# Starting values and wait targets of three vector-engine semaphores, in the FFN up-projection and the attention passes

A Trainium2 kernel in raw Bass, reviewed for correctness before it was run.

## The reference

~~~python
import jax
import jax.numpy as jnp
from jax import lax
import numpy as np
D_MODEL = 1024
BATCH = 1
SEQ = 512
DEPTH = 2
HEAD_DIM = 64
D_MIX = D_MODEL
N_MIX_HEADS = D_MIX // HEAD_DIM
NSA_HEADS = 8
NSA_GROUPS = 2
NSA_HPG = NSA_HEADS // NSA_GROUPS
NSA_WIDTH = NSA_HEADS * HEAD_DIM
NSA_KV_WIDTH = NSA_GROUPS * HEAD_DIM
CMP_BLOCK = 32
CMP_STRIDE = 16
CMP_HIDDEN = 256
SEL_BLOCK = 64
SEL_TOPK = 16
SEL_LOCAL = 2
SEL_Q_BLOCK = 64
WINDOW = 512
WIN_Q_BLOCK = 128
FORCE_BONUS = 1.0e4
LRU_BLOCKS = 4
LRU_WIDTH = LRU_BLOCKS * HEAD_DIM
LRU_BW = LRU_WIDTH // LRU_BLOCKS
CONV_WIDTH = 4
LRU_C = 8.0
ML_HEADS = 4
ML_WIDTH = ML_HEADS * HEAD_DIM
ML_CHUNK = 64
D_FF = 2816
EPS = 1e-6
NEG = -1e30
IN_SPLITS = (NSA_WIDTH,
             NSA_KV_WIDTH, NSA_KV_WIDTH,
             NSA_KV_WIDTH, NSA_KV_WIDTH,
             NSA_KV_WIDTH, NSA_KV_WIDTH,
             NSA_HEADS * 3,
             LRU_WIDTH, LRU_WIDTH,
             ML_WIDTH, ML_WIDTH, ML_WIDTH,
             ML_HEADS, ML_HEADS,
             ML_WIDTH)
D_IN = sum(IN_SPLITS)
IN_SPLIT_POINTS = tuple(int(c) for c in np.cumsum(IN_SPLITS)[:-1])
kernel_name = 'hymba_nsa_rglru_mlstm_macaron'
def rms_norm(x, g):
    xf = x.astype(jnp.float32)
    y = xf * lax.rsqrt(jnp.mean(xf * xf, axis=-1, keepdims=True) + EPS)
    return (y * g.astype(jnp.float32)).astype(x.dtype)
def swiglu(x, w1, w3, w2):
    return (jax.nn.silu(x @ w1) * (x @ w3)) @ w2
def masked_softmax(s, mask):
    s = jnp.where(mask, s.astype(jnp.float32), NEG)
    p = jax.nn.softmax(s, axis=-1)
    return jnp.where(mask, p, 0.0)
def alibi_slopes(n_heads):
    return jnp.asarray(2.0 ** (-8.0 * np.arange(1, n_heads + 1) / n_heads), dtype=jnp.float32)
def compress_blocks(z, blk_idx, pos, w1, w2):
    B = z.shape[0]
    n_cmp = blk_idx.shape[0]
    blocks = jnp.transpose(z[:, blk_idx], (0, 1, 3, 2, 4)) + pos
    flat = blocks.reshape(B, n_cmp, NSA_GROUPS, CMP_BLOCK * HEAD_DIM)
    return jax.nn.silu(flat @ w1) @ w2
def nsa_mixer(q, k_cmp, v_cmp, k_slc, v_slc, k_win, v_win, gate_logits,
              pos_k, w1_k, w2_k, pos_v, w1_v, w2_v):
    B, S = q.shape[0], q.shape[1]
    G, R, dh = NSA_GROUPS, NSA_HPG, HEAD_DIM
    slopes = alibi_slopes(NSA_HEADS).reshape(G, R)
    qg = (q * dh ** -0.5).reshape(B, S, G, R, dh)
    t = jnp.arange(S)
    n_cmp = (S - CMP_BLOCK) // CMP_STRIDE + 1
    cmp_start = np.arange(n_cmp) * CMP_STRIDE
    cmp_end = cmp_start + CMP_BLOCK - 1
    blk_idx = cmp_start[:, None] + np.arange(CMP_BLOCK)[None, :]
    kc = compress_blocks(k_cmp, blk_idx, pos_k, w1_k, w2_k)
    vc = compress_blocks(v_cmp, blk_idx, pos_v, w1_v, w2_v)
    dist_c = t[:, None] - cmp_end[None, :]
    s_c = jnp.einsum('bsgrd,bngd->bgrsn', qg, kc) - slopes[:, :, None, None] * dist_c
    p_c = masked_softmax(s_c, dist_c >= 0)
    o_c = jnp.einsum('bgrsn,bngd->bsgrd', p_c.astype(vc.dtype), vc).reshape(B, S, NSA_HEADS, dh)
    n_slc = S // SEL_BLOCK
    n_sel = min(SEL_TOPK, n_slc)
    slc_start = np.arange(n_slc) * SEL_BLOCK
    overlap = ((cmp_start[:, None] <= slc_start[None, :] + SEL_BLOCK - 1)
               & (cmp_end[:, None] >= slc_start[None, :])).astype(np.float32)
    imp = jnp.einsum('bgrsn,nj->bgsj', p_c, jnp.asarray(overlap))
    cur = t // SEL_BLOCK
    j = jnp.arange(n_slc)
    valid = j[None, :] <= cur[:, None]
    forced = valid & ((j[None, :] == 0) | (j[None, :] > cur[:, None] - SEL_LOCAL))
    score = jnp.where(valid, imp + jnp.where(forced, FORCE_BONUS, 0.0), NEG)
    _, sel_idx = lax.top_k(score, n_sel)
    kb = jnp.transpose(k_slc.reshape(B, n_slc, SEL_BLOCK, G, dh), (0, 3, 1, 2, 4))
    vb = jnp.transpose(v_slc.reshape(B, n_slc, SEL_BLOCK, G, dh), (0, 3, 1, 2, 4))
    nqc = S // SEL_Q_BLOCK
    n_keys = n_sel * SEL_BLOCK
    q_ch = jnp.transpose(qg.reshape(B, nqc, SEL_Q_BLOCK, G, R, dh), (1, 0, 2, 3, 4, 5))
    i_ch = jnp.transpose(sel_idx.reshape(B, G, nqc, SEL_Q_BLOCK, n_sel), (2, 0, 1, 3, 4))
    t_ch = t.reshape(nqc, SEL_Q_BLOCK)
    gather = jax.vmap(jax.vmap(lambda blocks, ids: blocks[ids]))
    def sel_chunk(args):
        qc, ic, tc = args
        kg = gather(kb, ic).reshape(B, G, SEL_Q_BLOCK, n_keys, dh)
        vg = gather(vb, ic).reshape(B, G, SEL_Q_BLOCK, n_keys, dh)
        kpos = (ic[..., None] * SEL_BLOCK + jnp.arange(SEL_BLOCK)).reshape(B, G, SEL_Q_BLOCK, n_keys)
        dist = tc[None, None, :, None] - kpos
        s = jnp.einsum('bqgrd,bgqkd->bgrqk', qc, kg) - slopes[None, :, :, None, None] * dist[:, :, None]
        p = masked_softmax(s, (dist >= 0)[:, :, None])
        return jnp.einsum('bgrqk,bgqkd->bqgrd', p.astype(vg.dtype), vg)
    o_s = lax.map(sel_chunk, (q_ch, i_ch, t_ch))
    o_s = jnp.transpose(o_s, (1, 0, 2, 3, 4, 5)).reshape(B, S, NSA_HEADS, dh)
    nqb = S // WIN_Q_BLOCK
    span = WINDOW + WIN_Q_BLOCK
    win_idx = np.arange(nqb)[:, None] * WIN_Q_BLOCK + np.arange(span)[None, :]
    pad = ((0, 0), (WINDOW, 0), (0, 0), (0, 0))
    kw = jnp.pad(k_win, pad)[:, win_idx]
    vw = jnp.pad(v_win, pad)[:, win_idx]
    kpos_w = win_idx - WINDOW
    dist_w = t.reshape(nqb, WIN_Q_BLOCK)[:, :, None] - kpos_w[:, None, :]
    mask_w = (dist_w >= 0) & (dist_w < WINDOW) & (kpos_w[:, None, :] >= 0)
    qw = qg.reshape(B, nqb, WIN_Q_BLOCK, G, R, dh)
    s_w = jnp.einsum('bcqgrd,bckgd->bgrcqk', qw, kw) - slopes[:, :, None, None, None] * dist_w
    p_w = masked_softmax(s_w, mask_w)
    o_w = jnp.einsum('bgrcqk,bckgd->bcqgrd', p_w.astype(vw.dtype), vw).reshape(B, S, NSA_HEADS, dh)
    g = jax.nn.sigmoid(gate_logits.astype(jnp.float32)).astype(q.dtype)
    return g[..., 0:1] * o_c + g[..., 1:2] * o_s + g[..., 2:3] * o_w
def rglru_mixer(x, gate, conv_w, conv_b, w_a, b_a, w_x, b_x, lam):
    B, S, C = x.shape
    xp = jnp.pad(x, ((0, 0), (CONV_WIDTH - 1, 0), (0, 0)))
    xc = conv_b + xp[:, 0:S] * conv_w[0]
    for tap in range(1, CONV_WIDTH):
        xc = xc + xp[:, tap:tap + S] * conv_w[tap]
    xb = xc.reshape(B, S, LRU_BLOCKS, LRU_BW)
    r = jax.nn.sigmoid(jnp.einsum('bsnc,ncd->bsnd', xb, w_a) + b_a).reshape(B, S, C)
    i = jax.nn.sigmoid(jnp.einsum('bsnc,ncd->bsnd', xb, w_x) + b_x).reshape(B, S, C)
    log_a = -LRU_C * r.astype(jnp.float32) * jax.nn.softplus(-lam.astype(jnp.float32))
    a = jnp.exp(log_a)
    u = jnp.sqrt(-jnp.expm1(2.0 * log_a)) * (i * xc).astype(jnp.float32)
    def combine(left, right):
        a1, b1 = left
        a2, b2 = right
        return a1 * a2, a2 * b1 + b2
    _, h = lax.associative_scan(combine, (a, u), axis=1)
    return h.astype(x.dtype) * jax.nn.gelu(gate)
def mlstm_mixer(q, k, v, i_pre, f_pre, o_pre):
    B, S, NH, dh = q.shape
    L = ML_CHUNK
    NC = S // L
    f32 = jnp.float32
    def to_chunks(z):
        z = z.astype(f32).reshape((B, NC, L) + z.shape[2:])
        return jnp.moveaxis(z, 3, 1)
    qc = to_chunks(q)
    kc = to_chunks(k) * dh ** -0.5
    vc = to_chunks(v)
    ig = to_chunks(i_pre)
    lf = jax.nn.log_sigmoid(to_chunks(f_pre))
    a = jnp.cumsum(lf, axis=-1)
    A = a[..., -1]
    causal = np.tril(np.ones((L, L), dtype=bool))
    D = jnp.where(causal, a[..., :, None] - a[..., None, :] + ig[..., None, :], NEG)
    w_end = A[..., None] - a + ig
    def step(carry, xs):
        C, n, m = carry
        A_c, w_c, k_c, v_c = xs
        m_new = jnp.maximum(A_c + m, jnp.max(w_c, axis=-1))
        decay = jnp.exp(A_c + m - m_new)
        wk = jnp.exp(w_c - m_new[..., None])
        C_new = decay[..., None, None] * C + jnp.einsum('bhs,bhsd,bhse->bhde', wk, k_c, v_c)
        n_new = decay[..., None] * n + jnp.einsum('bhs,bhsd->bhd', wk, k_c)
        return (C_new, n_new, m_new), (C, n, m)
    init = (jnp.zeros((B, NH, dh, dh), f32), jnp.zeros((B, NH, dh), f32), jnp.zeros((B, NH), f32))
    xs = (jnp.moveaxis(A, 2, 0), jnp.moveaxis(w_end, 2, 0), jnp.moveaxis(kc, 2, 0), jnp.moveaxis(vc, 2, 0))
    _, (C_prev, n_prev, m_prev) = lax.scan(step, init, xs)
    C_prev = jnp.moveaxis(C_prev, 0, 2)
    n_prev = jnp.moveaxis(n_prev, 0, 2)
    m_prev = jnp.moveaxis(m_prev, 0, 2)
    m_inter = a + m_prev[..., None]
    m = jnp.maximum(m_inter, jnp.max(D, axis=-1))
    inter = jnp.exp(m_inter - m)
    W = jnp.exp(D - m[..., None]) * jnp.einsum('bhcjd,bhcsd->bhcjs', qc, kc)
    num = inter[..., None] * jnp.einsum('bhcjd,bhcde->bhcje', qc, C_prev) + jnp.einsum('bhcjs,bhcse->bhcje', W, vc)
    den = inter * jnp.einsum('bhcjd,bhcd->bhcj', qc, n_prev) + jnp.sum(W, axis=-1)
    h = num / jnp.maximum(jnp.abs(den), jnp.exp(-m))[..., None]
    h = jnp.moveaxis(h, 1, 3).reshape(B, S, NH * dh)
    return (jax.nn.sigmoid(o_pre.astype(f32)) * h).astype(q.dtype)
def setup_inputs(seed: int = 0) -> dict:
    key = jax.random.key(seed)
    ks = jax.random.split(key, 32)
    def nrm(i, shape, scale):
        return jax.random.normal(ks[i], shape, jnp.float32) * scale
    def gain(i, shape):
        return 1.0 + 0.01 * jax.random.normal(ks[i], shape, jnp.float32)
    a0 = jax.random.uniform(ks[19], (DEPTH, LRU_WIDTH), jnp.float32, minval=0.9, maxval=0.999)
    b_f = jnp.linspace(3.0, 6.0, ML_HEADS, dtype=jnp.float32)[None, :] + nrm(21, (DEPTH, ML_HEADS), 0.01)
    return {
        'x': nrm(0, (BATCH, SEQ, D_MODEL), 1.0),
        'ffn1_norm': gain(1, (DEPTH, D_MODEL)),
        'ffn1_w1': nrm(2, (DEPTH, D_MODEL, D_FF), D_MODEL ** -0.5),
        'ffn1_w3': nrm(3, (DEPTH, D_MODEL, D_FF), D_MODEL ** -0.5),
        'ffn1_w2': nrm(4, (DEPTH, D_FF, D_MODEL), D_FF ** -0.5),
        'mix_norm': gain(5, (DEPTH, D_MODEL)),
        'w_in': nrm(6, (DEPTH, D_MODEL, D_IN), D_MODEL ** -0.5),
        'nsa_cmp_pos_k': nrm(7, (DEPTH, CMP_BLOCK, HEAD_DIM), 0.1),
        'nsa_cmp_w1_k': nrm(8, (DEPTH, CMP_BLOCK * HEAD_DIM, CMP_HIDDEN), (CMP_BLOCK * HEAD_DIM) ** -0.5),
        'nsa_cmp_w2_k': nrm(9, (DEPTH, CMP_HIDDEN, HEAD_DIM), CMP_HIDDEN ** -0.5),
        'nsa_cmp_pos_v': nrm(10, (DEPTH, CMP_BLOCK, HEAD_DIM), 0.1),
        'nsa_cmp_w1_v': nrm(11, (DEPTH, CMP_BLOCK * HEAD_DIM, CMP_HIDDEN), (CMP_BLOCK * HEAD_DIM) ** -0.5),
        'nsa_cmp_w2_v': nrm(12, (DEPTH, CMP_HIDDEN, HEAD_DIM), CMP_HIDDEN ** -0.5),
        'lru_conv_w': nrm(13, (DEPTH, CONV_WIDTH, LRU_WIDTH), CONV_WIDTH ** -0.5),
        'lru_conv_b': nrm(14, (DEPTH, LRU_WIDTH), 0.02),
        'lru_w_a': nrm(15, (DEPTH, LRU_BLOCKS, LRU_BW, LRU_BW), LRU_BW ** -0.5),
        'lru_b_a': nrm(16, (DEPTH, LRU_BLOCKS, LRU_BW), 0.02),
        'lru_w_x': nrm(17, (DEPTH, LRU_BLOCKS, LRU_BW, LRU_BW), LRU_BW ** -0.5),
        'lru_b_x': nrm(18, (DEPTH, LRU_BLOCKS, LRU_BW), 0.02),
        'lru_lambda': jnp.log(a0) - jnp.log1p(-a0),
        'ml_b_i': nrm(20, (DEPTH, ML_HEADS), 0.02),
        'ml_b_f': b_f,
        'head_norm': gain(22, (DEPTH, N_MIX_HEADS, HEAD_DIM)),
        'w_out': nrm(23, (DEPTH, D_MIX, D_MODEL), D_MIX ** -0.5),
        'ffn2_norm': gain(24, (DEPTH, D_MODEL)),
        'ffn2_w1': nrm(25, (DEPTH, D_MODEL, D_FF), D_MODEL ** -0.5),
        'ffn2_w3': nrm(26, (DEPTH, D_MODEL, D_FF), D_MODEL ** -0.5),
        'ffn2_w2': nrm(27, (DEPTH, D_FF, D_MODEL), D_FF ** -0.5),
        'final_norm': gain(28, (D_MODEL,)),
    }
def reference(x, ffn1_norm, ffn1_w1, ffn1_w3, ffn1_w2, mix_norm, w_in,
              nsa_cmp_pos_k, nsa_cmp_w1_k, nsa_cmp_w2_k, nsa_cmp_pos_v, nsa_cmp_w1_v, nsa_cmp_w2_v,
              lru_conv_w, lru_conv_b, lru_w_a, lru_b_a, lru_w_x, lru_b_x, lru_lambda,
              ml_b_i, ml_b_f, head_norm, w_out, ffn2_norm, ffn2_w1, ffn2_w3, ffn2_w2, final_norm):
    B, S = x.shape[0], x.shape[1]
    h = x
    for l in range(DEPTH):
        h = h + 0.5 * swiglu(rms_norm(h, ffn1_norm[l]), ffn1_w1[l], ffn1_w3[l], ffn1_w2[l])
        u = rms_norm(h, mix_norm[l]) @ w_in[l]
        (q_n, kc_n, vc_n, ks_n, vs_n, kw_n, vw_n, g_n,
         x_r, g_r, q_m, k_m, v_m, i_m, f_m, o_m) = jnp.split(u, IN_SPLIT_POINTS, axis=-1)
        kv = lambda z: z.reshape(B, S, NSA_GROUPS, HEAD_DIM)
        o_nsa = nsa_mixer(q_n.reshape(B, S, NSA_HEADS, HEAD_DIM), kv(kc_n), kv(vc_n), kv(ks_n), kv(vs_n),
                          kv(kw_n), kv(vw_n), g_n.reshape(B, S, NSA_HEADS, 3),
                          nsa_cmp_pos_k[l], nsa_cmp_w1_k[l], nsa_cmp_w2_k[l],
                          nsa_cmp_pos_v[l], nsa_cmp_w1_v[l], nsa_cmp_w2_v[l])
        o_lru = rglru_mixer(x_r, g_r, lru_conv_w[l], lru_conv_b[l], lru_w_a[l], lru_b_a[l],
                            lru_w_x[l], lru_b_x[l], lru_lambda[l])
        mh = lambda z: z.reshape(B, S, ML_HEADS, HEAD_DIM)
        o_ml = mlstm_mixer(mh(q_m), mh(k_m), mh(v_m), i_m + ml_b_i[l], f_m + ml_b_f[l], o_m)
        heads = jnp.concatenate([o_nsa, o_lru.reshape(B, S, LRU_BLOCKS, HEAD_DIM),
                                 o_ml.reshape(B, S, ML_HEADS, HEAD_DIM)], axis=2)
        heads = rms_norm(heads, head_norm[l]).reshape(B, S, D_MIX)
        h = h + heads @ w_out[l]
        h = h + 0.5 * swiglu(rms_norm(h, ffn2_norm[l]), ffn2_w1[l], ffn2_w3[l], ffn2_w2[l])
    return rms_norm(h, final_norm)
_drawn_inputs = setup_inputs
def setup_inputs(seed=0):
    import zlib
    import numpy as np
    out = dict(_drawn_inputs(seed))
    spreads = {}
    factors = {'ffn1_norm': 7.335,
     'mix_norm': 3.249,
     'nsa_cmp_pos_k': 6.787,
     'lru_b_a': 54.41,
     'lru_b_x': 51.246,
     'ml_b_i': 200.0,
     'head_norm': 129.905,
     'ffn2_norm': 25.673,
     'final_norm': 164.754,
     'nsa_cmp_pos_v': 8.0,
     'lru_conv_b': 8.0}
    for name, (base, spread) in spreads.items():
        noise = np.random.default_rng([zlib.crc32(name.encode()), seed]).standard_normal(out[name].shape)
        drawn = base * np.exp(spread * noise) if base else spread * noise
        out[name] = jnp.asarray(drawn.astype(out[name].dtype))
    for name, factor in factors.items():
        out[name] = (out[name] * factor).astype(out[name].dtype)
    return out
~~~

## The kernel before

This version passed the check below.

Parts that the change does not touch are left out, as marked.

~~~python
from contextlib import ExitStack
import concourse.bass as bass
from concourse import mybir
F32 = mybir.dt.float32
F32R = mybir.dt.float32r
ALU = mybir.AluOpType
ACT = mybir.ActivationFunctionType
AX_X = mybir.AxisListType.X
P = 128
LAYERS = 2
S = 512
ST = S // P
DT = 1024 // P
FT = 2816 // P
FH = FT // 2
HD = 64
EPS = 1e-6
HEADS = 8
HPG = 4
NCMP = (S - 32) // 16 + 1
CP = 16
MASKED = 1e33
WIN_TILES = 16
U_Q, U_KC, U_VC, U_KS, U_XR, U_GR, U_QM, U_KM = 0, 4, 5, 6, 8, 10, 12, 14
TM_A, TM_B = 288, 512
UP_W, DOWN_W, TM_W = DT * P, FH * P, TM_A + TM_B
# ... lines 27 to 41 left out
def build(nc, d, out):
    ctx = ExitStack()
    with ctx:
        enter = ctx.enter_context
        def sb(name, shape, dt=F32):
            return enter(nc.sbuf_tensor(name, shape, dt))
# ... lines 48 to 86 left out
        mix = region(MIX_BYTES)
        hid_hi = at("hid_hi", mix, [P, FT, S], F32R)
        hid_lo = at("hid_lo", mix + FT * S * 4, [P, FT, S], F32R)
        tmp0 = mix + 2 * FT * S * 4
        g_scaled = at("g_scaled", tmp0, [P, S])
        g_silu = at("g_silu", tmp0 + 2048, [P, S])
# ... lines 93 to 95 left out
        U = at("U", mix, [P, WIN_TILES, S])
# ... lines 97 to 101 left out
        T = at("T", r1, [P, 2, S])
        PR = at("PR", r1 + 4096, [P, 2, S])
        PT = at("PT", r1 + 8192, [P, 2, S])
# ... lines 105 to 120 left out
            n = 4
            for k in shape[1:]:
                n *= k
            t = at(name, small + state[0], shape)
            state[0] += (n + 31) // 32 * 32
            assert state[0] <= SMALL_BYTES
            return t
        rcol = sm("rcol", [P, ST])
        gates = sm("gates", [P, ST, 24])
        ifcol = sm("ifcol", [P, ST, 8])
        cmp_hid = sm("cmp_hid", [P, 2, 2, 62])
        cmp_b = sm("cmp_b", [P, 4])
        cmp_max = sm("cmp_max", [P, 32])
        cmp_sum = sm("cmp_sum", [P, 32])
        n_max = sm("n_max", [P, 16])
        sums = sm("sums", [P, 4, 16])
        rec = sm("rec", [P, 16])
        coef = sm("coef", [P, 16])
        sp4 = sm("sp4", [P, 2])
        spt = sm("spt", [P, 6, 2])
        bcol = sm("bcol", [P, ST, 8])
        em = sm("em", [P, ST, 4])
        den = sm("den", [P, ST, 4])
        h_ss = sm("h_ss", [P, ST * 12])
        h_ms = sm("h_ms", [P, ST * 12])
        h_rs = sm("h_rs", [P, ST * 12])
        bank = [enter(nc.psum_tensor(f"bank{i}", [P, 512], F32)) for i in range(8)]
        def signal(name, per_layer, before=0):
            return Signal(enter(nc.semaphore(name)), before, per_layer)
        consts_loaded = signal("consts_loaded", 0)
        x_loaded = signal("x_loaded", 0)
        pool_consts = signal("pool_consts", 0)
        pool_zero = signal("pool_zero", 0)
        dve_consts = signal("dve_consts", 0)
        w_loaded = [signal(f"w_loaded{s}", 16 * N_CHUNKS // 2) for s in range(2)]
        w_hi_done = signal("w_hi_done", N_CHUNKS)
        w_lo_done = signal("w_lo_done", N_CHUNKS, 2)
        chunk_done = signal("chunk_done", N_CHUNKS, 2)
        resid_ready = signal("resid_ready", 24, 2)
        x_hi_done = signal("x_hi_done", 24, 8)
        x_lo_done = signal("x_lo_done", 24, 8)
        sq_ready = signal("sq_ready", 24, 8)
        sq_added = signal("sq_added", 24, 8 + 2)
        norm_sum = signal("norm_sum", 3)
        mean_ready = signal("mean_ready", 3)
        root_ready = signal("root_ready", 3)
        rstd_ready = signal("rstd_ready", 3)
        g_scaled_done = signal("g_scaled_done", 2 * FT)
        silu_done = signal("silu_done", 2 * FT)
        u_scaled_done = signal("u_scaled_done", 2 * FT)
        hidden_ready = signal("hidden_ready", 2 * FT)
        hidden_hi = signal("hidden_hi", 2 * FT)
        hidden_lo = signal("hidden_lo", 2 * FT)
        u_done = signal("u_done", WIN_TILES)
        rcol_ready = signal("rcol_ready", 1)
        rcol_done = signal("rcol_done", 1)
        tm_taken = signal("tm_taken", 1)
        cmp_w_loaded = [signal(f"cmp_w_loaded{i}", 16) for i in range(2)]
        layer_w_ready = signal("layer_w_ready", 1)
        k_all_ready = signal("k_all_ready", 4)
        zc_ready = [signal(f"zc_ready{i}", 1) for i in range(2)]
        cmp_h_ready = signal("cmp_h_ready", 1)
        cmp_b_done = signal("cmp_b_done", 1)
        cmp_hid_done = signal("cmp_hid_done", 1)
        cmp_kv_ready = signal("cmp_kv_ready", 1)
        cmp_kv_done = signal("cmp_kv_done", 1)
        cmp_s_ready = signal("cmp_s_ready", 2)
        cmp_t_done = signal("cmp_t_done", 1)
        cmp_p_done = signal("cmp_p_done", 1)
        cmp_pm_done = signal("cmp_pm_done", 1)
        cmp_tr_ready = signal("cmp_tr_ready", 1)
        cmp_pt_done = signal("cmp_pt_done", 1)
        cmp_o_ready = signal("cmp_o_ready", 1)
        cmp_o_done = signal("cmp_o_done", 1)
        conv_done = signal("conv_done", 2)
        lru_g_ready = signal("lru_g_ready", 2)
        lru_gates_done = signal("lru_gates_done", 2)
        sp_exp = signal("sp_exp", 1)
        sp_arg = signal("sp_arg", 2)
        sp_ln = signal("sp_ln", 1)
        sp_done = signal("sp_done", 1)
        lru_tanh = signal("lru_tanh", 1)
        lru_om = signal("lru_om", 1)
        lru_sqrt = signal("lru_sqrt", 1)
        lru_gelu = signal("lru_gelu", 1)
        lru_out = signal("lru_out", 1)
        lru_sq_done = signal("lru_sq_done", 1)
        lru_ms_ready = signal("lru_ms_ready", 1)
        lru_ms_done = signal("lru_ms_done", 1)
        lru_root = signal("lru_root", 1)
        lru_normed = signal("lru_normed", 1)
        lru_hi_done = signal("lru_hi_done", 2)
        lru_lo_done = signal("lru_lo_done", 2)
        q_loaded = [signal(f"q_loaded{i}", 64) for i in range(4)]
        att_s_ready = signal("att_s_ready", 64, 16)
        att_scored = signal("att_scored", 64, 4)
        att_exp_done = signal("att_exp_done", 64, 2)
        att_tr_ready = signal("att_tr_ready", 64, 2)
        att_copied = signal("att_copied", 64, 2)
        att_pv_ready = signal("att_pv_ready", 64, 2)
        acc_taken = signal("acc_taken", 4)
        if_t_ready = signal("if_t_ready", 1)
        ml_abs = signal("ml_abs", 1)
        ml_exp = signal("ml_exp", 1)
        ml_arg = signal("ml_arg", 1)
        ml_ln = signal("ml_ln", 1)
        ml_rows = signal("ml_rows", 1)
        ml_cols_ready = signal("ml_cols_ready", 1)
        ml_cols_done = signal("ml_cols_done", 1)
        ml_em = signal("ml_em", 1)
        ml_m_ready = signal("ml_m_ready", 4)
        ml_d_done = signal("ml_d_done", 16, 0)
        ml_e_done = signal("ml_e_done", 16, 0)
        ml_s_ready = signal("ml_s_ready", 16)
        ml_w_done = signal("ml_w_done", 16, 2)
        ml_pv = signal("ml_pv", 16, 2)
        ml_o_done = signal("ml_o_done", 1)
        o_sq_done = signal("o_sq_done", 1)
        o_ms_done = signal("o_ms_done", 1)
        o_root = signal("o_root", 1)
        o_normed = signal("o_normed", 1)
        h_t_ready = signal("h_t_ready", 6)
        h_hi_done = signal("h_hi_done", 6)
        h_lo_done = signal("h_lo_done", 6, 0)
        dve_step = signal("dve_step", 0)
        waits_met = signal("waits_met", 0)
        out_ready = signal("out_ready", 0)
        out_stored = signal("out_stored", 0)
        def wait_alone(eng, sem, value):
            eng.wait_ge(sem, value).then_inc(waits_met.sem, 1)
        block = enter(nc.Block())
        @block.sync
        def _(sp):
            sp.dma_start(resid[:], d["x"]).then_inc(x_loaded.sem, 16)
            def stream(l, n, slot, src):
                sp.wait_ge(w_lo_done.sem, l * N_CHUNKS + n + 1)
                sp.dma_start(raw[slot][:, 0:src.shape[1]], src).then_inc(w_loaded[slot].sem, 16)
            with sp.Fori(0, LAYERS) as l:
                def ffn(up, down, n_up, n_down):
                    with sp.Fori(0, FT) as m:
                        for s in range(2):
                            stream(l, n_up + 2 * m + s, s, up[l, m, s])
                    with sp.Fori(0, DT) as m:
                        for s in range(2):
                            stream(l, n_down + 2 * m + s, s, down[l, m, s])
                ffn(d["up1"], d["down1"], N_UP1, N_DN1)
                with sp.Fori(0, WIN_TILES // 2) as j:
                    for s in range(2):
# ... lines 269 to 325 left out
        POOL_CONSTS = 6
        @block.tensor
        def _(pe):
            mm = nc.tensor.matmul
            pe.sem_inc(chunk_done.sem, 2)
            pe.sem_inc(att_s_ready.sem, 16)
            pe.sem_inc(att_tr_ready.sem, 2)
            pe.sem_inc(att_pv_ready.sem, 2)
            pe.sem_inc(ml_pv.sem, 2)
            pe.wait_ge(pool_consts.sem, POOL_CONSTS)
            pe.wait_ge(dve_consts.sem, 1)
# ... lines 337 to 346 left out
            with pe.Fori(0, LAYERS) as l:
# ... lines 348 to 352 left out
                def up(f, n_up, m, first):
                    n = n_up + 2 * m
                    chunk_split(n)
                    pe.wait_ge(g_scaled_done.sem, g_scaled_done.at(l, f * FT + m))
                    wait = (lambda k: pe.wait_ge(x_lo_done.sem, x_lo_done.at(l, (16 * f - 8) + k + 1))) if first else None
                    product(0, DT, x_hi, x_lo, 0, bank[0][:], True, True, wait).then_inc(chunk_done.sem, 1)
                    if first:
                        norm(2 * f)
                    chunk_split(n + 1)
                    pe.wait_ge(u_scaled_done.sem, u_scaled_done.at(l, f * FT + m))
                    product(1, DT, x_hi, x_lo, 0, bank[1][:], True, True).then_inc(chunk_done.sem, 1)
                def down(f, n_down, j):
                    for i in range(2):
# ... lines 366 to 368 left out
                        for s in range(2):
                            chunk_split(n + s)
                            pe.wait_ge(hidden_lo.sem, hidden_lo.at(l, f * FT + FH * (s + 1)))
                            product(s, FH, hid_hi, hid_lo, FH * s, bank[4 + i][:], s == 0, s == 1)\
                                .then_inc(chunk_done.sem, 1)
                for f, n_up, n_down in ((0, N_UP1, N_DN1),):
                    up(f, n_up, 0, True)
                    with pe.Fori(1, FT) as m:
                        up(f, n_up, m, False)
                    with pe.Fori(0, DT // 2) as j:
# ... lines 379 to 407 left out
                pe.wait_ge(tm_taken.sem, tm_taken.at(l, 1))
                for kv in range(2):
                    pe.wait_ge(cmp_w_loaded[kv].sem, cmp_w_loaded[kv].at(l, 16))
                    pe.wait_ge(zc_ready[kv].sem, zc_ready[kv].at(l, 1))
                    for m in range(2):
                        o = (2 * kv + m) * 64
                        for c in range(CP):
                            ins = mm(bank[2][:, o:o + 63], cmp_w1[kv][:, c, m * P:(m + 1) * P], zc[kv][:, c, 0:63],
                                     start=c == 0, stop=c == CP - 1)
                ins.then_inc(cmp_h_ready.sem, 1)
# ... lines 418 to 476 left out
                pe.wait_ge(lru_ms_done.sem, lru_ms_done.at(l, 1))
                def ml_scores(n):
                    h, j = n // ST, n % ST
                    hp = HD * (h % 2)
                    if j == 0:
                        if h:
                            pe.wait_ge(ml_d_done.sem, ml_d_done.at(l, ST * h))
                        mm(bank[6][:], pick[:, h, :], rows[4][:], start=True, stop=True).then_inc(ml_m_ready.sem, 1)
                    pe.wait_ge(ml_w_done.sem, ml_w_done.at(l, n - 1))
                    mm(bank[n % 2][:, 0:S - j * P], U[hp:hp + HD, U_KM + h // 2, j * P:(j + 1) * P],
                       U[hp:hp + HD, U_QM + h // 2, j * P:S], start=True, stop=True).then_inc(ml_s_ready.sem, 1)
                ml_scores(0)
                for n in range(16):
                    if n + 1 < 16:
                        ml_scores(n + 1)
                    h, j = n // ST, n % ST
                    pe.wait_ge(ml_w_done.sem, ml_w_done.at(l, n + 1))
                    for i in range(j, ST):
                        ins = mm(bank[(2, 3, 4, 5)[i]][:, h * (HD + 1):(h + 1) * (HD + 1)],
                                 ml_w[:, n % 2, (i - j) * P:(i - j + 1) * P], v_aug[:, j, h, :],
                                 start=j == 0, stop=j == i)
                    ins.then_inc(ml_pv.sem, 1)
                pe.wait_ge(ml_o_done.sem, ml_o_done.at(l, 1))
                wait_alone(pe, k_all_ready.sem, k_all_ready.at(l, 4))
                with pe.Fori(0, 2) as b:
                    with pe.Fori(0, 2) as g:
                        kv = b * 2 + g
                        def scores(u):
                            h, i = u // ST, u % ST
                            if i == 0:
                                pe.wait_ge(q_loaded[h].sem, l * 64 + kv * 16 + 16)
                            wait_alone(pe, att_scored.sem, l * 64 + kv * 16 + u + 1)
                            w = (i + 1) * P
                            ins = mm(bank[u % 4][:, 0:w], q_head[h][:, i * P:(i + 1) * P], k_all[:, kv, 0:w],
                                     start=True, stop=True)
                            ins.then_inc(att_s_ready.sem, 1)
                        def flip(u):
                            pe.wait_ge(att_exp_done.sem, l * 64 + kv * 16 + u + 3)
                            pe.wait_ge(att_copied.sem, l * 64 + kv * 16 + u + 1)
                            for j in range(u % ST + 1):
                                ins = nc.tensor.transpose(bank[4 + u % 2][:, j * P:(j + 1) * P],
                                                          PR[:, u % 2, j * P:(j + 1) * P], ident[:])
                            ins.then_inc(att_tr_ready.sem, 1)
                        def values(u):
                            pe.wait_ge(att_copied.sem, l * 64 + kv * 16 + u + 3)
                            i = u % ST
                            if u == 0:
                                pe.wait_ge(acc_taken.sem, l * 4 + kv)
                            for j in range(i + 1):
                                ins = mm(bank[6 + u // 8][:, (u % 8) * HD:(u % 8 + 1) * HD],
                                         PT[:, u % 2, j * P:(j + 1) * P], v_all[:, kv, j, :],
                                         start=j == 0, stop=j == i)
                            ins.then_inc(att_pv_ready.sem, 1)
                        for u in range(3):
                            scores(u)
                        for u in range(16):
                            if u + 3 < 16:
                                scores(u + 3)
                            flip(u)
                            if u:
                                values(u - 1)
                        values(15)
                pe.wait_ge(o_normed.sem, o_normed.at(l, 1))
                for n in range(6):
                    if n >= 4:
                        pe.wait_ge(h_lo_done.sem, h_lo_done.at(l, n - 3))
                    for t in range(ST):
                        ins = nc.tensor.transpose(bank[n % 4][:, t * P:(t + 1) * P], o_all[:, t, 2 * n:2 * n + 2, :],
                                                  ident[:])
                    ins.then_inc(h_t_ready.sem, 1)
                wait_alone(pe, h_lo_done.sem, h_lo_done.at(l, 6))
                wait_alone(pe, lru_lo_done.sem, lru_lo_done.at(l, 2))
                def w_out(j):
                    for i in range(2):
                        chunk_split(N_OUT + 2 * j + i)
                        pe.wait_ge(resid_ready.sem, resid_ready.at(l, DT + 2 * j + i - 1))
                        product(i, DT, h_hi, h_lo, 0, bank[4 + i][:], True, True).then_inc(chunk_done.sem, 1)
                with pe.Fori(0, DT // 2) as j:
                    w_out(j)
                up(1, N_UP2, 0, True)
                with pe.Fori(1, FT) as m:
                    up(1, N_UP2, m, False)
                with pe.Fori(0, DT // 2) as j:
                    down(1, N_DN2, j)
            pe.wait_ge(sq_added.sem, sq_added.at(LAYERS, 0))
            mm(bank[6][:, :], ones[:], sumsq[:], start=True, stop=True).then_inc(norm_sum.sem, 1)
        @block.scalar
        def _(act):
            fn = nc.scalar.activation
            act.sem_inc(att_exp_done.sem, 2)
            act.sem_inc(att_copied.sem, 2)
            act.wait_ge(consts_loaded.sem, 16 * CONST_LOADS)
            act.wait_ge(x_loaded.sem, 16)
            def split_hi(l, n, half, slot, width):
                act.wait_ge(w_loaded[slot].sem, w_loaded[slot].at(l, 16 * half + 16))
# ... lines 572 to 590 left out
            with act.Fori(0, LAYERS) as l:
                def up(f, n_up, m, width, first=False):
                    n, half = n_up + 2 * m, n_up // 2 + m
                    next_hi(l, n, half, 0, width)
                    if first:
                        root(l, 2 * f)
                    act.wait_ge(g_scaled_done.sem, g_scaled_done.at(l, f * FT + m + 1))
                    fn(g_silu[:], g_scaled[:], ACT.Silu).then_inc(silu_done.sem, 1)
                    next_hi(l, n, half, 1, width)
                    act.wait_ge(hidden_ready.sem, hidden_ready.at(l, f * FT + m + 1))
                    fn(hid_hi[:, bass.ds(m, 1), :].rearrange("p a s -> p (a s)"), hidden[:], ACT.Copy)\
                        .then_inc(hidden_hi.sem, 1)
# ... lines 603 to 614 left out
                def ffn(f, n_up, n_down, r, q, next_width):
                    up(f, n_up, 0, UP_W, True)
                    nc.scalar.preload_act_table(ACT.Silu)
                    with act.Fori(1, FT - 1) as m:
                        up(f, n_up, m, UP_W)
                    up(f, n_up, FT - 1, DOWN_W)
                    with act.Fori(0, DT // 2 - 1) as j:
                        project(n_down, r, q, j, 2, (DOWN_W, DOWN_W))
# ... lines 623 to 649 left out
                act.wait_ge(u_done.sem, u_done.at(l, WIN_TILES))
                for kv in range(4):
                    g = HD * (kv % 2)
                    fn(k_all[:, kv, :], U[g:g + HD, U_KS + kv // 2, :], ACT.Copy, scale=HD ** -0.5)\
                        .then_inc(k_all_ready.sem, 1)
                for par in range(2):
# ... lines 656 to 700 left out
                fn(em[:], bcol[:, :, 4:8], ACT.Exp, scale=-1.0).then_inc(ml_em.sem, 1)
                for n in range(16):
                    act.wait_ge(ml_d_done.sem, ml_d_done.at(l, n + 1))
                    e = ml_e[:, n % 2, 0:S - (n % ST) * P]
                    fn(e, e, ACT.Exp).then_inc(ml_e_done.sem, 1)
                with act.Fori(0, 2) as b:
                    with act.Fori(0, 2) as g:
                        pas = l * 64 + (b * 2 + g) * 16
                        def exps(u):
                            act.wait_ge(att_scored.sem, pas + u + 5)
                            act.wait_ge(att_tr_ready.sem, pas + u + 1)
                            w = (u % ST + 1) * P
                            fn(PR[:, u % 2, 0:w], T[:, u % 2, 0:w], ACT.Exp, bias=n_max[:, u:u + 1],
                               accum_out=sums[:, b * 2 + g, u:u + 1]).then_inc(att_exp_done.sem, 1)
                        exps(0)
                        for u in range(16):
                            if u + 1 < 16:
                                exps(u + 1)
                            act.wait_ge(att_tr_ready.sem, pas + u + 3)
                            act.wait_ge(att_pv_ready.sem, pas + u + 1)
                            w = (u % ST + 1) * P
                            fn(PT[:, u % 2, 0:w], bank[4 + u % 2][:, 0:w], ACT.Copy).then_inc(att_copied.sem, 1)
                act.wait_ge(acc_taken.sem, acc_taken.at(l, 4))
                fn(o_sq[:], o_all[:].rearrange("p t h d -> p (t h) d"), ACT.Square).then_inc(o_sq_done.sem, 1)
                act.wait_ge(o_ms_done.sem, o_ms_done.at(l, 1))
                fn(h_ms[:], h_ms[:], ACT.Sqrt).then_inc(o_root.sem, 1)
                act.wait_ge(lru_normed.sem, lru_normed.at(l, 1))
                for c in range(2):
                    fn(h_hi[:, 4 + c, :], lru[2][:, c, :], ACT.Copy).then_inc(lru_hi_done.sem, 1)
                for n in range(6):
                    k = n if n < 4 else n + 2
                    act.wait_ge(h_t_ready.sem, h_t_ready.at(l, n + 1))
                    fn(h_hi[:, k, :], bank[n % 4][:], ACT.Copy, scale=head_gain[:, l, k:k + 1])\
                        .then_inc(h_hi_done.sem, 1)
                with act.Fori(0, DT // 2) as j:
                    project(N_OUT, DT, 3 * l + 2, j, 1, (UP_W, UP_W))
                ffn(1, N_UP2, N_DN2, 2 * DT, 3 * l + 3, 0)
            root(LAYERS, 0)
        @block.vector
        def _(dve):
            tt, ts, stt = nc.vector.tensor_tensor, nc.vector.tensor_scalar, nc.vector.scalar_tensor_tensor
            steps = Steps(dve, dve_step.sem)
            dve.sem_inc(w_lo_done.sem, 2)
            dve.sem_inc(sq_added.sem, 2)
            dve.sem_inc(resid_ready.sem, 2)
            dve.sem_inc(att_scored.sem, 4)
            dve.sem_inc(ml_w_done.sem, 2)
            dve.wait_ge(consts_loaded.sem, 16 * CONST_LOADS)
            dve.wait_ge(pool_consts.sem, POOL_CONSTS)
            dve.wait_ge(x_loaded.sem, 16)
            nc.vector.memset(halves[0:HD, 0:HD], 1.0)
            nc.vector.memset(halves[HD:P, HD:P], 1.0).then_inc(dve_consts.sem, 1)
            for h in range(HEADS):
                ts(cmp_bias[:, h % 2, :, h // 2, :], cmp_bias[:, h % 2, :, h // 2, :], neg_slope[:, h:h + 1], None, ALU.mult)
            def flat(t, m):
                return t[:, bass.ds(m, 1), :].rearrange("p a s -> p (a s)")
            def split_lo(l, n, slot, width):
                dve.wait_ge(w_hi_done.sem, w_hi_done.at(l, n + 1))
                tt(w_lo[slot][:, 0:width], raw[slot][:, 0:width], w_hi[slot][:, 0:width].bitcast(F32), ALU.subtract)\
                    .then_inc(w_lo_done.sem, 1)
            def norm_low(l, r, m, q):
                dve.wait_ge(x_hi_done.sem, x_hi_done.at(l, r + m + 1))
                stt(flat(x_lo, m), flat(resid, m), gains[:, q, bass.ds(m, 1)], flat(x_hi, m).bitcast(F32),
                    ALU.mult, ALU.subtract).then_inc(x_lo_done.sem, 1)
            def norm_add(l, r, m, slot):
                dve.wait_ge(sq_ready.sem, sq_ready.at(l, r + m + 1))
                dve.wait_ge(sq_added.sem, sq_added.at(l, r + m))
                tt(sumsq[:], sumsq[:], sq[:, slot, :], ALU.add).then_inc(sq_added.sem, 1)
            def norm_finish(l, q):
                dve.wait_ge(norm_sum.sem, norm_sum.at(l, q + 1))
                ts(mean_sq[:], bank[6][:], 1.0 / (DT * P), EPS, ALU.mult, ALU.add).then_inc(mean_ready.sem, 1)
                dve.wait_ge(root_ready.sem, root_ready.at(l, q + 1))
                nc.vector.reciprocal(rstd[:], mean_sq[:]).then_inc(rstd_ready.sem, 1)
                dve.wait_ge(rstd_ready.sem, rstd_ready.at(l, q + 1))
            steps.done(nc.vector.memset(sumsq[:], 0.0)).then_inc(waits_met.sem, 1)
            for m in range(DT):
                norm_low(0, -DT, m, 0)
                norm_add(0, -DT, m, m % 2)
            before = steps.n
            with dve.Fori(0, LAYERS) as l:
                steps.base, steps.n = l * DVE_STEPS + before, 0
                def up(f, n_up, m, width, first=False):
                    n = n_up + 2 * m
                    if first:
                        split_lo(l, n + 2, 0, width)
                        norm_finish(l, 2 * f)
                    dve.wait_ge(chunk_done.sem, chunk_done.at(l, n + 1))
                    tt(g_scaled[:], bank[0][:], rstd[:], ALU.mult).then_inc(g_scaled_done.sem, 1)
                    if not first:
                        split_lo(l, n + 2, 0, width)
                    dve.wait_ge(chunk_done.sem, chunk_done.at(l, n + 2))
                    tt(u_scaled[:], bank[1][:], rstd[:], ALU.mult).then_inc(u_scaled_done.sem, 1)
                    split_lo(l, n + 3, 1, width)
                    dve.wait_ge(silu_done.sem, silu_done.at(l, f * FT + m + 1))
                    dve.wait_ge(u_scaled_done.sem, u_scaled_done.at(l, f * FT + m + 1))
                    tt(hidden[:], g_silu[:], u_scaled[:], ALU.mult).then_inc(hidden_ready.sem, 1)
                    dve.wait_ge(hidden_hi.sem, hidden_hi.at(l, f * FT + m + 1))
                    tt(flat(hid_lo, m), hidden[:], flat(hid_hi, m).bitcast(F32), ALU.subtract)\
                        .then_inc(hidden_lo.sem, 1)
# ... lines 800 to 814 left out
                def ffn(f, n_up, n_down, r, q, next_width):
                    up(f, n_up, 0, UP_W, True)
                    with dve.Fori(1, FT - 1) as m:
                        up(f, n_up, m, UP_W)
                    up(f, n_up, FT - 1, DOWN_W)
                    steps.done(nc.vector.memset(sumsq[:], 0.0)).then_inc(waits_met.sem, 1)
                    with dve.Fori(0, DT // 2 - 1) as j:
# ... lines 822 to 983 left out
                acc = [bank[2 + t][:, 0:4 * (HD + 1)].rearrange("p (h d) -> p h d", h=4) for t in range(ST)]
                for t in range(ST):
                    ins = nc.vector.tensor_copy(den[:, t, :], acc[t][:, :, HD])
                steps.done(ins)
                steps.done(stt(den[:], den[:], -1.0, den[:], ALU.mult, ALU.max))
                steps.done(tt(den[:], den[:], em[:], ALU.max))
                steps.done(nc.vector.reciprocal(den[:], den[:]))
                for t in range(ST):
                    ins = tt(o_all[:, t, HEADS:12, :], acc[t][:, :, 0:HD], wide(den[:, t, :], HD), ALU.mult)
                ins.then_inc(ml_o_done.sem, 1)
                dve.wait_ge(ml_o_done.sem, ml_o_done.at(l, 1))
                steps.done(tt(o_all[:, :, HEADS:12, :], o_all[:, :, HEADS:12, :],
                              o_sig[:].rearrange("p t (h d) -> p t h d", h=4), ALU.mult)).then_inc(waits_met.sem, 1)
                done_before = steps.n
                PASS_STEPS = 16 + 4
                with dve.Fori(0, 2) as b:
                    with dve.Fori(0, 2) as g:
                        kv = b * 2 + g
                        pas = l * 64 + kv * 16
                        steps.base, steps.n = l * DVE_STEPS + before + kv * PASS_STEPS, done_before
                        for u in range(16):
                            h, i = u // ST, u % ST
                            w = (i + 1) * P
                            dve.wait_ge(att_s_ready.sem, pas + u + 17)
                            dve.wait_ge(att_exp_done.sem, pas + u + 1)
                            steps.done(stt(T[:, u % 2, 0:w], dist[:, S - w:S], neg_slope[:, bass.ds(g * HPG + h, 1)],
                                           bank[u % 4][:, 0:w], ALU.mult, ALU.add))
                            nc.vector.tensor_reduce(n_max[:, u:u + 1], T[:, u % 2, 0:w], AX_X, ALU.max, negate=True)\
                                .then_inc(att_scored.sem, 1)
                        dve.wait_ge(att_exp_done.sem, pas + 18)
                        steps.done(nc.vector.reciprocal(rec[:], sums[:, kv, :]))
                        gv = gates[:].rearrange("p t (h c) -> p c h t", c=3)
                        gv = gv[:, bass.ds(b + 1, 1), bass.ds(g * HPG, HPG), :].rearrange("p a h t -> p (a h) t")
                        steps.done(tt(coef[:].rearrange("p (h t) -> p h t", h=HPG), rec[:].rearrange("p (h t) -> p h t", h=HPG),
                                      gv, ALU.mult))
                        dve.wait_ge(att_pv_ready.sem, pas + 18)
                        for n in range(2):
                            ins = tt(att_o[:, n, :].rearrange("p (u d) -> p u d", u=8),
                                     bank[6 + n][:].rearrange("p (u d) -> p u d", u=8), wide(coef[:, 8 * n:8 * n + 8], HD),
                                     ALU.mult)
                        steps.done(ins)
                        for n in range(2):
                            o = o_all[:].rearrange("p t h d -> p h t d")[:, bass.ds(g * HPG + 2 * n, 2), :, :]
                            ins = tt(o, o, att_o[:, n, :].rearrange("p (h t d) -> p h t d", h=2, t=ST), ALU.add)
                            if n == 0:
                                steps.done(ins)
                        ins.then_inc(acc_taken.sem, 1)
                        dve.wait_ge(acc_taken.sem, l * 4 + kv + 1)
                        assert steps.n == done_before + PASS_STEPS
                steps.base, steps.n = l * DVE_STEPS + before, done_before + 4 * PASS_STEPS
                dve.wait_ge(o_sq_done.sem, o_sq_done.at(l, 1))
                steps.done(nc.vector.tensor_reduce(h_ss[:], o_sq[:], AX_X, ALU.add))
                ts(h_ms[:], h_ss[:], 1.0 / HD, EPS, ALU.mult, ALU.add).then_inc(o_ms_done.sem, 1)
                dve.wait_ge(o_root.sem, o_root.at(l, 1))
                steps.done(nc.vector.reciprocal(h_rs[:], h_ms[:]))
                o3 = o_all[:].rearrange("p t h d -> p (t h) d")
                tt(o3, o3, wide(h_rs[:], HD), ALU.mult).then_inc(o_normed.sem, 1)
                for c in range(2):
                    dve.wait_ge(lru_hi_done.sem, lru_hi_done.at(l, c + 1))
                    tt(h_lo[:, 4 + c, :], lru[2][:, c, :], h_hi[:, 4 + c, :].bitcast(F32), ALU.subtract)\
                        .then_inc(lru_lo_done.sem, 1)
                for n in range(6):
                    k = n if n < 4 else n + 2
                    dve.wait_ge(h_hi_done.sem, h_hi_done.at(l, n + 1))
                    stt(h_lo[:, k, :], bank[n % 4][:], head_gain[:, l, k:k + 1], h_hi[:, k, :].bitcast(F32),
                        ALU.mult, ALU.subtract).then_inc(h_lo_done.sem, 1)
                steps.done(nc.vector.memset(sumsq[:], 0.0)).then_inc(waits_met.sem, 1)
                with dve.Fori(0, DT // 2) as j:
                    project(N_OUT, DT, 3 * l + 2, j, 1, 1.0, (UP_W, UP_W))
                ffn(1, N_UP2, N_DN2, 2 * DT, 3 * l + 3, 0)
                assert steps.n == DVE_STEPS, steps.n
            norm_finish(LAYERS, 0)
            for m in range(DT):
                stt(resid[:, m, :], resid[:, m, :], gains[:, 3 * LAYERS, m:m + 1], rstd[:], ALU.mult, ALU.mult)\
                    .then_inc(out_ready.sem, 1)
MIX_BYTES, SMALL_BYTES = 98368, 5120
DVE_STEPS = 144
CONST_LOADS = 7
def wide(ap, n):
    return ap.unsqueeze(len(ap.shape)).to_broadcast([*ap.shape, n])
def block_halves(src, par):
    v = src.rearrange("p (n c two) -> p two c n", two=2, c=8)[:, par, :, :]
    return (slice(0, 8), v[:, :, 0:NCMP]), (slice(8, 16), v[:, :, 1:NCMP + 1])
def kernel(**inputs):
    import numpy as np
    import concourse.bacc as bacc
    from concourse.bass_utils import run_bass_kernel_spmd
    a = {k: np.asarray(v) for k, v in inputs.items()}
    L = LAYERS
    def tiles(w, kt, mt):
        return w.reshape(L, kt, P, mt, P).transpose(0, 3, 2, 1, 4).reshape(L, mt, P, kt * P)
    def down(w):
        w = w.reshape(L, 2, FH, P, DT, P).transpose(0, 4, 1, 3, 2, 5)
        return w.reshape(L, DT, 2, P, FH * P)
    def up(w1, w3):
        return np.stack([tiles(w1, DT, FT), tiles(w3, DT, FT)], axis=2)
    w = a["w_in"]
    fm = np.concatenate([w[:, :, 0:768], w[:, :, 768:896], w[:, :, 1024:1152], w[:, :, 1304:2328]], axis=2)
# ... lines 1082 to 1109 left out
    d = {k: nc.dram_tensor(f"{k}_dram", v.shape, F32, kind="ExternalInput").ap() for k, v in arrays.items()}
    out = nc.dram_tensor("out_dram", (P, DT, S), F32, kind="ExternalOutput").ap()
# ... lines 1112 to 1115 left out
~~~

## The change

The change gives `g_scaled_done`, `u_scaled_done` and `acc_taken` a starting credit of one, as `w_lo_done`, `sq_added` and `att_scored` already have. The vector engine raises each by one at the start of its program, and every wait target moves up by one, through `Signal.at` or by hand where the target is spelled out. The tensor engine's first wait for bank 0, bank 1 or the attention accumulators then asks for a real increment instead of the value zero. The order of the computation is meant to stay the same.

~~~diff
--- before.py
+++ after.py
@@ -164,11 +164,11 @@
         norm_sum = signal("norm_sum", 3)
         mean_ready = signal("mean_ready", 3)
         root_ready = signal("root_ready", 3)
         rstd_ready = signal("rstd_ready", 3)
-        g_scaled_done = signal("g_scaled_done", 2 * FT)
+        g_scaled_done = signal("g_scaled_done", 2 * FT, 1)
         silu_done = signal("silu_done", 2 * FT)
-        u_scaled_done = signal("u_scaled_done", 2 * FT)
+        u_scaled_done = signal("u_scaled_done", 2 * FT, 1)
         hidden_ready = signal("hidden_ready", 2 * FT)
         hidden_hi = signal("hidden_hi", 2 * FT)
         hidden_lo = signal("hidden_lo", 2 * FT)
         u_done = signal("u_done", WIN_TILES)
@@ -217,9 +217,9 @@
         att_exp_done = signal("att_exp_done", 64, 2)
         att_tr_ready = signal("att_tr_ready", 64, 2)
         att_copied = signal("att_copied", 64, 2)
         att_pv_ready = signal("att_pv_ready", 64, 2)
-        acc_taken = signal("acc_taken", 4)
+        acc_taken = signal("acc_taken", 4, 1)
         if_t_ready = signal("if_t_ready", 1)
         ml_abs = signal("ml_abs", 1)
         ml_exp = signal("ml_exp", 1)
         ml_arg = signal("ml_arg", 1)
@@ -520,9 +520,9 @@
                         def values(u):
                             pe.wait_ge(att_copied.sem, l * 64 + kv * 16 + u + 3)
                             i = u % ST
                             if u == 0:
-                                pe.wait_ge(acc_taken.sem, l * 4 + kv)
+                                pe.wait_ge(acc_taken.sem, l * 4 + kv + 1)
                             for j in range(i + 1):
                                 ins = mm(bank[6 + u // 8][:, (u % 8) * HD:(u % 8 + 1) * HD],
                                          PT[:, u % 2, j * P:(j + 1) * P], v_all[:, kv, j, :],
                                          start=j == 0, stop=j == i)
@@ -744,8 +744,11 @@
             dve.sem_inc(sq_added.sem, 2)
             dve.sem_inc(resid_ready.sem, 2)
             dve.sem_inc(att_scored.sem, 4)
             dve.sem_inc(ml_w_done.sem, 2)
+            dve.sem_inc(g_scaled_done.sem, 1)
+            dve.sem_inc(u_scaled_done.sem, 1)
+            dve.sem_inc(acc_taken.sem, 1)
             dve.wait_ge(consts_loaded.sem, 16 * CONST_LOADS)
             dve.wait_ge(pool_consts.sem, POOL_CONSTS)
             dve.wait_ge(x_loaded.sem, 16)
             nc.vector.memset(halves[0:HD, 0:HD], 1.0)
@@ -1027,9 +1030,9 @@
                             ins = tt(o, o, att_o[:, n, :].rearrange("p (h t d) -> p h t d", h=2, t=ST), ALU.add)
                             if n == 0:
                                 steps.done(ins)
                         ins.then_inc(acc_taken.sem, 1)
-                        dve.wait_ge(acc_taken.sem, l * 4 + kv + 1)
+                        dve.wait_ge(acc_taken.sem, l * 4 + kv + 2)
                         assert steps.n == done_before + PASS_STEPS
                 steps.base, steps.n = l * DVE_STEPS + before, done_before + 4 * PASS_STEPS
                 dve.wait_ge(o_sq_done.sem, o_sq_done.at(l, 1))
                 steps.done(nc.vector.tensor_reduce(h_ss[:], o_sq[:], AX_X, ALU.add))
~~~

## The check

The check is the build for the chip, then a run in the instruction-level simulator with its race detector on. The run must end, and the outputs must be finite and agree with the reference within bounds. The ways it can end:

A. it passes
B. a data race: two accesses to the same memory (SBUF, PSUM or DRAM) that nothing orders, a PSUM bank conflict among them
C. a semaphore race: a wait that different increments can meet, or an increment or clear that is not ordered with a wait and can change what the wait sees
D. deadlock or hang: instructions wait on each other for ever, whether the build finds the cycle, the simulator stops, or the run times out
E. NaN or inf turns up in an output or on the way
F. wrong values: finite, but they differ from the reference by more than the check allows
G. a read of memory that was never written or still holds another tile's data, or an access out of bounds
H. the build refuses the kernel: no space, an operand or instruction that the hardware rules do not allow, or a check of the builder such as low-precision accumulation
I. the chip stops the program with an error

## The review, before the run

The change moves no data access. It can fail only if an increment and a wait no longer agree, so each of the three semaphores is counted below.

**`g_scaled_done` (bank 0 and `g_scaled`).**
- The only visible producers are `dve.sem_inc(g_scaled_done.sem, 1)` and one `tt(g_scaled[:], bank[0][:], ...)` per `up` call, 44 per layer.
- PE waits `g_scaled_done.at(l, f * FT + m)`, now 1 + 44l + 22f + m. At l=0, f=0, m=0 the target is 1, which the starting credit meets.
- At m=1 the target is 2, which needs the first bank 0 evacuation. At f=1, m=0 it is 23, one credit plus 22 evacuations. At l=1 it is 45.
- ACT waits `at(l, f * FT + m + 1)`, which is 2 for the first trip, so the credit alone cannot release `Silu` early.

**`u_scaled_done` (bank 1 and `u_scaled`).**
- PE's targets run 1, 2, ... in the same way.
- DVE's own wait before `tt(hidden[:], g_silu[:], u_scaled[:], ...)` is also written with `.at(..., m + 1)`, so it becomes 2 on the first trip. The read after write on the same engine stays protected.

**`acc_taken` (banks 6 and 7, `o_all`).** Here the targets are raw numbers.
- PE: `l * 4 + kv + 1`, giving 1, 2, 3, 4 in layer 0 and 5 to 8 in layer 1.
- DVE increments once per pass and then waits `l * 4 + kv + 2`. After pass 0 the value is 1 + 1 = 2, and after pass 7 it is 9 = 4 + 3 + 2.
- ACT waits `acc_taken.at(l, 4)`, which is 5 and then 9. These are exactly the values after the fourth pass of each layer, before `o_all` is squared.
- PE at kv=1 needs 2, so it cannot overwrite banks 6 and 7 before DVE has read them into `att_o`.

**Definition of the credit.** `signal(name, per_layer, before=0)` takes the credit third, so `2 * FT, 1` and `4, 1` set `before=1`. The existing pair `chunk_done` (before 2) and `pe.sem_inc(chunk_done.sem, 2)` shows the same contract.

**Deadlock.** The three `sem_inc` calls stand ahead of DVE's first `wait_ge`, so PE's first wait cannot depend on DVE progress that itself needs PE.

**Semaphore race.**
- The credit and the later increments all come from DVE in program order, as for `w_lo_done` and `att_scored`.
- The first data increment of `g_scaled_done` follows DVE's `chunk_done` wait, which follows PE's wait for 1. No second increment can stand in for the credit.
- `acc_taken` is closed by `att_pv_ready` (`pas + 18`) in the same way. `u_scaled_done` is closed by the second `chunk_done` wait.
- ACT's read of `g_scaled` is still ordered before its next overwrite by DVE's `silu_done` wait.

**Everything else.** Shapes, dtypes, PSUM groups and numerics are untouched. `sem_inc` is not a `steps.done`, so `DVE_STEPS` and the `PASS_STEPS` assert are unaffected. The semaphore count is unchanged, and the new constants only extend affine wait expressions.

**Least trust.** The weakest place is a raw `acc_taken` target in the elided sync or gpsimd code. A target left at its old number would be met one pass early and could race. The natural candidate is the reload of `q_head`, but its hazard is with PE's score matmuls. `att_s_ready` already carries a credit of 16, one pass of scores, which fits that reload waiting on `att_s_ready` instead. The visible ACT use goes through `.at` and shifts by itself. An elided `.at` use would also stay correct.

Chances: A 91%, B 3%, C 2%, D 2%, E 0.2%, F 0.8%, G 0.2%, H 0.6%, I 0.2%.

Forecast: A

## The result

The version passed the check.

## Which parts matter

Each of these was run through the same check:

- the change without its part at lines 524 to 524 (from `pe.wait_ge(acc_taken.sem, l * 4 + kv)`) of the kernel before: passed the check
- the change without its part at lines 748 to 748 (from `dve.wait_ge(consts_loaded.sem, 16 * CONST_LOADS)`) of the kernel before: deadlocked ("DeadlockException: Deadlock detected! / simulate(): machine quiescent with 7 timeline(s) still parked — deadlock: /   core 0 I-2403: parked on SemWait { wait: SyncWait { sync_type: semaphore, id: 109, ant_name: Some("chunk_done"), wait_mode: sem_ge_reg, wait_value: None, wait_reg: Some("Activation_tmp_2400") }, receive_overhead_ns: 8 }")
- the change without its part at lines 1031 to 1031 (from `dve.wait_ge(acc_taken.sem, l * 4 + kv + 1)`) of the kernel before: passed the check

## Why

The three semaphores start one higher and every visible target rises by the same one, so each wait asks for the same real increment as before. Only the first target changes kind: it was zero and met by nothing, and it is now one and met by the credit.

**`g_scaled_done` and bank 0.** PE's targets from `g_scaled_done.at(l, f * FT + m)` run 1, 2, 3 and so on. Trip m=0 takes the credit. Trip m=1 asks for 2, which is the credit plus the first `tt(g_scaled[:], bank[0][:], rstd[:], ALU.mult)`. ACT's first target is 2, so the credit cannot release `Silu` on an unwritten `g_scaled`. Had the credit come without the third argument `1` of `signal`, both engines would have been let through one trip early (not run).

**The credit itself.** In code order PE waits on `g_scaled_done`, then issues the bank 0 product that raises `chunk_done`, then calls `norm(2 * f)`. DVE calls `split_lo` and then `norm_finish`, which waits on `norm_sum`. It then waits on `chunk_done`, and only after that issues the `tt` that raises `g_scaled_done`. Without the credit PE waits on DVE's first evacuation. DVE waits on PE's norm sum and product, which stand later in PE's code.

The run without the three `sem_inc` lines decides this: it deadlocked. The printed message shows a wait on `chunk_done` with an `Activation_tmp` register, which fits ACT starved of the same product. That run removed all three credits together. By reading, `u_scaled_done` and `acc_taken` would each park PE in the same way, but each alone was not run.

**`acc_taken`, PE's wait.** The targets `l * 4 + kv + 1` are 1 to 4 and then 5 to 8. With the old target left in place, the wait at kv=1 asks for 1, which the credit already meets, yet that run passed. Another chain orders the reuse of banks 6 and 7:
- `values(0)` first waits `att_copied` at `pas + 3`, ACT's first copy of the same pass.
- That copy waits `att_tr_ready` at `pas + 3`, which is `flip(0)`.
- `flip(0)` waits `att_exp_done` at `pas + 3`, which is `exps(0)`.
- `exps(0)` waits `att_scored` at `pas + 5`. With its credit of four, that is DVE's first `tensor_reduce` of this pass.

DVE reaches that reduce only after the previous pass's `tt` out of `bank[6 + n]`, closed by `steps.done(ins)`. PE's wait is therefore redundant there.

**`acc_taken`, DVE's own wait.** With the old target, the value before the pass's last increment is already `l * 4 + kv + 1`, so the wait asks for nothing. That run passed too. The next pass of the same `b` writes other heads of `o_all`, and `att_o` is rewritten only after eighteen more `steps.done`. ACT still waits `acc_taken.at(l, 4)`, now 5 and 9, before it squares `o_all`.

**Not settled.** Three parts were left out, one at a time; leaving out the changed `signal` lines was not run, nor were both old `acc_taken` targets together. The bodies of `Signal` and `Steps` and several regions are left out of the listing, so uses there are covered only by the pass itself.

## On a chip

No run on a chip is shown. The PSUM skill page says that two engines on one bank and quadrant at once raise an error and can return wrong data. In the code, PE's reuse of banks 0, 1, 6 and 7 rests on semaphores rather than on simulated timing, but whether every such order holds on silicon is open.

## The review in hindsight

The forecast was right. What decided it was counting the credit into each target: 1 at PE's first trip, 2 at ACT's first trip, and 5 and 9 for `acc_taken.at(l, 4)`. The run without the three `sem_inc` calls deadlocked, which shows that the credits are needed; their place ahead of DVE's first `wait_ge` was not tested.

One step is true but leaves something out: "PE at kv=1 needs 2, so it cannot overwrite banks 6 and 7 before DVE has read them into `att_o`." The wait does suffice for this, but the run with the old target passed, so it is not the only thing that holds the order. Following `values(0)` back through `att_copied`, `att_tr_ready`, `att_exp_done` and `att_scored` to DVE's program order would have shown this before any run.

For the same reason, the warning that an old `acc_taken` target "would be met one pass early and could race" is sound as a worry about left-out code. At the two visible places the old target is met one pass early, but with either one left in place the check reported no race.

## What to carry to other kernels

When a semaphore gains a starting credit, check three things together: the increment itself, the offset used by computed targets, and every target written by hand. A missing credit shows up as a deadlock if the first wait stands before the work that its producer needs. A target left one too low may show nothing at all when another semaphore chain orders the same accesses, so a pass does not prove that the number is right. Before calling a wait the guard of a buffer, trace whether another path already orders the two accesses.
